# A change to a kernel

A Trainium2 kernel in Tile. Each change is traced through the code before it is run; then its result is given, and at the end why.

## The inputs

From the reference program:

~~~python
D_MODEL = 1024
BATCH = 1
SEQ = 512
DEPTH = 1
HEAD_DIM = 64
A_HEADS = 8
A_Q_RANK = 256
A_V_LATENT = 128
IDX_HEADS = 8
IDX_DIM = 64
B_HEADS = 8
D_FF = 2816
MAX_TOPK = 256
Q_BLOCK = 128
ROPE_THETA = 10000.0
EPS = 1e-6
A_WIDTH = A_HEADS * HEAD_DIM
B_WIDTH = B_HEADS * HEAD_DIM
IN_SPLITS = (A_Q_RANK, HEAD_DIM, A_V_LATENT, IDX_DIM, IDX_HEADS,
             B_WIDTH, B_WIDTH, B_WIDTH, D_MODEL, D_MODEL)
IN_COLS = sum(IN_SPLITS)
CHUNK = 64
D_MIX = D_MODEL
M_HEADS = 4
M_WIDTH = D_MIX // 2
M_HEAD_DIM = M_WIDTH // M_HEADS
CONV_WIDTH = 4
A_HEADS_2 = 4
A_WIDTH_2 = D_MIX - M_WIDTH
A_HEAD_DIM = A_WIDTH_2 // A_HEADS_2
A_QK_DIM = A_HEAD_DIM // 2
IN_SIZES = (2 * M_WIDTH, M_WIDTH, M_WIDTH, M_HEADS, M_HEADS, A_WIDTH_2, A_WIDTH_2, A_WIDTH_2)
IN_COLS_2 = sum(IN_SIZES)
IN_SPLITS_2 = tuple(int(s) for s in np.cumsum(IN_SIZES)[:-1])
N_GROUPS = 4
EXPERTS_PER_GROUP = 8
N_EXPERTS = N_GROUPS * EXPERTS_PER_GROUP
TOP_K = 2
D_EXPERT = D_MODEL // 2
def setup_inputs(seed=0):
    out = dict(first_inputs(seed))
    for name, value in second_inputs(seed + 1).items():
        if name != "x":
            out[name + "_2"] = value
    return out
def setup_inputs(seed=0):
    import zlib
    import numpy as np
    out = dict(_drawn_inputs(seed))
    spreads = {}
    factors = {'g_cq': 3.033,
     'g_q_a': 5.344,
     'g_k_a': 6.546,
     'g_ffn2': 3.176,
     'norm1_w_2': 2.833,
     'b_igate_2': 64.0,
     'conv_b_2': 37.592,
     'm_norm_w_2': 40.44,
     'q_norm_w_2': 5.538,
     'k_norm_w_2': 5.764,
     'lambda_k1_2': 64.0,
     'a_norm_w_2': 33.112,
     'b_group_2': 29.056,
     'b_expert_2': 39.336,
     'norm2_w_2': 8.0}
    for name, (base, spread) in spreads.items():
        noise = np.random.default_rng([zlib.crc32(name.encode()), seed]).standard_normal(out[name].shape)
        drawn = base * np.exp(spread * noise) if base else spread * noise
        out[name] = __import__('jax').numpy.asarray(drawn.astype(out[name].dtype))
    for name, factor in factors.items():
        out[name] = (out[name] * factor).astype(out[name].dtype)
    return out
~~~

## The kernel

This version passes the check below. Parts that the changes do not touch are left out, as marked.

~~~python
from contextlib import ExitStack
import numpy as np
import concourse.bass as bass
from concourse import mybir
F32 = mybir.dt.float32
F32R = mybir.dt.float32r
BF = mybir.dt.bfloat16
I32 = mybir.dt.int32
AF = mybir.ActivationFunctionType
OP = mybir.AluOpType
AX = mybir.AxisListType
PSUM = bass.MemoryType.PSUM
T = 512
D = 1024
ND = 8
FF = 2816
NFF = 22
EPS = 1e-6
NEG = -1.0e30
TWO_PI = 2.0 * np.pi
PART = (0, 1, 2, 1)
OFF = (0, 0, 0, 384)
# ... lines 23 to 29 stand in the diff
        self.at, self.parts, self.n = {}, [], 0
    def add(self, name, a):
        a = np.asarray(a)
        self.at[name] = (self.n, a.shape[1])
        self.parts.append(a)
# ... lines 35 to 62 left out
    c.add("slots", np.tile(np.arange(64, dtype=f), (128, 1)))
# ... lines 64 to 83 left out
    c.add("q_norm", np.tile(i["q_norm_w_2"][0], 2)[:, None])
    c.add("k_norm", np.tile(i["k_norm_w_2"][0], 2)[:, None])
# ... lines 86 to 92 left out
def blocks(w):
    K, M = w.shape
    return w.reshape(K // 128, 128, M // 128, 128).transpose(1, 2, 0, 3).reshape(128, M // 128, K // 128, 128)
def rows(w):
    K, M = w.shape
    return w.reshape(K // 128, 128, M).transpose(1, 0, 2).reshape(128, K * M // 128)
def pad(w, m=128):
    return np.concatenate([w, np.zeros((w.shape[0], m - w.shape[1]), w.dtype)], 1)
def flat(a):
    return a.reshape(128, -1)
# ... lines 103 to 108 stand in the diff
    w = i["w_in"][0]
    o = np.cumsum([0, 256, 64, 128, 64, 8, 512, 512, 512, 1024, 1024])
    part = [w[:, o[n]:o[n + 1]] for n in range(10)]
# ... lines 112 to 126 stand in the diff
    assert n * CH == a.shape[1]
    return np.ascontiguousarray(a.reshape(128, n, CH).transpose(1, 0, 2))
def pack_moe(g, u, d):
    E = g.shape[0]
# ... lines 131 to 151 left out
class Stream:
# ... lines 153 to 155 left out
        self.raw, self.hl = {}, {}
# ... lines 157 to 162 left out
            t = self.k.p_raw.tile([128, CH], F32, name="raw")
            self.k.nc.sync.dma_start(t, self.ap[n])
            self.raw[n] = t
    def split(self, m):
        n, c = divmod(m * SP, CH)
        if n < self.n:
            nc, r = self.k.nc, self.raw[n][:, c:c + SP]
            h = self.k.p_wh.tile([128, SP], F32R, name="wh")
            l = self.k.p_wl.tile([128, SP], F32R, name="wl")
            with self.k.hp():
                nc.scalar.copy(h, r)
                nc.vector.tensor_sub(l, r, h.bitcast(F32))
            self.hl[m] = (h, l)
            if c + SP == CH:
                self.raw.pop(n)
                self.dma()
# ... lines 179 to 188 left out
class Kernel:
# ... lines 190 to 192 left out
        self.c_n = 0
    def pool(self, ctx, name, bufs, **k):
        return ctx.enter_context(self.tc.tile_pool(name=name, bufs=bufs, **k))
    def hp(self, off=4000):
        return self.tc.high_priority(offset=off)
    def con(self, name, lo=0, n=None):
        o, w = self.cat[name]
        return self.c_con[:, o + lo:o + (w if n is None else lo + n)]
# ... lines 201 to 203 left out
    def vec(self, name, j=0, n=1):
        o, _ = self.vat[name]
        return self.c_vec[:, o + j:o + j + n]
# ... lines 207 to 209 left out
    def build(self):
        nc, aps = self.nc, self.aps
        with ExitStack() as ctx:
            P = lambda n, b=1, **k: self.pool(ctx, n, b, **k)
# ... lines 214 to 228 stand in the diff
                    self.mixer1("g_ffn2")
                if self.upto > 2:
# ... lines 231 to 239 left out
    def begin(self):
        nc, aps = self.nc, self.aps
        self.c_con = self.p_con.tile([128, aps["con"].shape[1]], F32, name="c_con")
        self.c_vec = self.p_con.tile([128, aps["vec"].shape[1]], F32, name="c_vec")
# ... lines 244 to 255 left out
        self.ident = self.con("ident")
        self.ones = self.con("ones")
        self.norm_begin("g_ffn1")
        for d in range(ND):
            self.norm_split(d)
        for d in range(ND):
# ... lines 262 to 271 stand in the diff
    def mm(self):
        return self.p_mm.tile([128, T], F32, name="mm", tag="mm")
    def at(self, shape=None):
        return self.p_at.tile(shape or [128, T], F32, name="at", tag="at")
# ... lines 276 to 283 stand in the diff
        n = len(xh)
        for k in range(n):
            h, l = self.stream.take()
            mm(p, h, xh[k], start=(k == 0), stop=False)
            mm(p, h, xl[k], start=False, stop=False)
            mm(p, l, xh[k], start=False, stop=(k == n - 1))
# ... lines 290 to 296 stand in the diff
                t = slice(b * 128, b * 128 + 128)
                mm(pv[b], self.xh[k][:, t], wh, start=(k == 0), stop=False)
                mm(pv[b], self.xh[k][:, t], wl, start=False, stop=False)
# ... lines 300 to 308 stand in the diff
    def rsqrt(self, out, v):
        m = self.mhalf if len(v.shape) == 2 else self.mhalf[:, :, None]
        self.nc.gpsimd.tensor_tensor(out, v, m.to_broadcast(list(v.shape)), op=OP.pow)
    def bcast(self, *c):
        p = self.at()
        m = 128 // len(c)
        for b in range(4):
            for e, x in enumerate(c):
                self.nc.tensor.matmul(p[m * e:m * e + m, b * 128:b * 128 + 128], x[:, b:b + 1].to_broadcast([128, m]), self.ident,
                                      start=True, stop=True)
        return p
    def sums(self, out, sq, rhs=None, rows=128):
        rhs = self.ones[:, :1] if rhs is None else rhs
        for b in range(4):
            self.nc.tensor.matmul(out[:, b], sq[:rows, b * 128:b * 128 + 128], rhs[:rows], start=True, stop=True)
    def norm_begin(self, g):
        self.g = g
        self.xh, self.xl = [None] * ND, [None] * ND
        self.acc = self.p_s1.tile([128, T], F32, name="acc")
# ... lines 328 to 334 stand in the diff
    def norm_square(self, d):
        nc = self.nc
        x = self.xT[d]
# ... lines 338 to 344 stand in the diff
        nc = self.nc
        with self.hp(100):
            p = self.at([128, 4, 1])
            self.sums(p, self.acc)
# ... lines 349 to 352 left out
            if rows:
                pb = self.bcast(self.rs)
                self.rsb = self.p_s1.tile([128, T], F32, name="rsb")
                nc.scalar.copy(self.rsb, pb)
    def residual(self, d, p, s, nxt):
# ... lines 358 to 362 left out
        elif nxt:
            if d == 0:
                self.norm_begin(nxt)
# ... lines 366 to 371 stand in the diff
        for j in range(NFF):
            pg = self.dense(xh, xl)
# ... lines 374 to 396 stand in the diff
        nc.vector.tensor_copy(a, pi)
        nc.vector.tensor_scalar(a, a, self.con("invf"), None, op0=OP.mult)
        magic = float(1.5 * 2 ** 23)
# ... lines 400 to 402 left out
        for out, quarter in ((self.rsn, 0.0), (self.rc, 0.25)):
# ... lines 404 to 410 left out
            if quarter:
                nc.vector.tensor_scalar(r, r, float(np.pi / 2), None, op0=OP.add)
# ... lines 413 to 425 stand in the diff
    def _mixer1(self, nxt):
# ... lines 427 to 440 stand in the diff
            ch.append(h)
            cl.append(l)
            sq = self.wk()
            nc.scalar.activation(sq, p, AF.Square)
# ... lines 445 to 450 left out
        rs2 = one([128, 4], "rs2")
# ... lines 452 to 454 left out
        nc.vector.tensor_scalar(v, v, EPS, None, op0=OP.add)
# ... lines 456 to 461 left out
        sq = self.wk()
        nc.scalar.activation(sq[:64], p[:64], AF.Square)
        kraw = self.wk()
        nc.scalar.activation(kraw, p, AF.Copy, scale=self.vec("g_k"))
        pst = self.at([128, 4, 1])
        self.sums(pst, sq, rows=64)
        fk = one([128, 4], "fk")
        nc.vector.scalar_tensor_tensor(fk, pst[:, :, 0], 1.0 / 64, rs2, op0=OP.mult, op1=OP.mult)
# ... lines 470 to 476 stand in the diff
        nc.scalar.copy(kx[:64], kk[64:])
        nc.scalar.copy(kx[64:], kk[:64])
        self.dump("kk", kk)
        p = self.dense(self.xh, self.xl)
        wr = self.wk()
        nc.scalar.copy(wr[:8], p[:8])
        pt = self.at([128, 4, 8])
# ... lines 484 to 489 left out
        p = self.dense(self.xh, self.xl)
        vr = self.wk()
        nc.scalar.copy(vr, p)
# ... lines 493 to 507 stand in the diff
            nc.scalar.activation(sq, p, AF.Square)
# ... lines 509 to 521 stand in the diff
            for h in range(8):
                r0 = 64 * (h % 2)
                k_ = kk if h % 2 else kx
                p = self.at()
                nc.tensor.matmul(p[:, :n], qi[h // 2][r0:r0 + 64, b * 128:b * 128 + 128], k_[r0:r0 + 64, :n], start=True, stop=True)
                r = self.wk()
                nc.scalar.activation(r[:, :n], p[:, :n], AF.Relu)
                if h == 0:
                    nc.vector.tensor_scalar(s, r[:, :n], wt[:, b, h:h + 1], None, op0=OP.mult)
# ... lines 531 to 615 stand in the diff
        xs = []
        for b in range(4):
# ... lines 618 to 624 stand in the diff
        nc.vector.scalar_tensor_tensor(mx[:, 1], mx[:, 0], -1.0, f, op0=OP.mult, op1=OP.mult)
        for b in range(4):
            n = 128 * b + 128
            nc.scalar.activation(xs[b][:, :n], xs[b][:, :n], AF.Exp, bias=mx[:, 1, b:b + 1], scale=f[:, b:b + 1],
                                 accum_out=mx[:, 2, b:b + 1])
        r = self.small([128, 4], "rsum")
        nc.vector.reciprocal(r, mx[:, 2])
# ... lines 632 to 643 stand in the diff
        o = self.at()
# ... lines 645 to 677 stand in the diff
            nc.vector.tensor_tensor_reduce(out=lv[:, 2 * j], in0=lv[:, 2 * j], in1=lv[:, 2 * j + 1], scale=1.0, scalar=0.0,
                                           op0=OP.mult, op1=OP.add, accum_out=ls[:, j:j + 1])
        nc.scalar.activation(ls[:, :2], ls[:, :2], AF.Exp)
        nlam = one([128, 1], "nlam")
# ... lines 682 to 688 stand in the diff
        self.norm_end()
# ... lines 690 to 696 stand in the diff
        nc.vector.tensor_scalar(lf, lf, self.vec("b_gate", 1)[0:4], None, op0=OP.add)
        nc.scalar.activation(t1, lf, AF.Abs)
        nc.scalar.activation(t1, t1, AF.Exp, scale=-1.0)
        nc.scalar.activation(t1, t1, AF.Ln, bias=1.0)
# ... lines 701 to 705 left out
        nc.vector.tensor_tensor_scan(m, lf, gi, 0.0, OP.add, OP.max)
        fl = self.wk(p=4)
        one4 = self.ones[0:4]
        for b in range(4):
# ... lines 710 to 716 stand in the diff
        for b in range(4):
            nc.tensor.transpose(pt[:, b], gt[:, b * 128:b * 128 + 128], self.ident[:64, :64])
        em = one([128, 4, 4], "em")
        nc.scalar.activation(em, pt[:, :, 32:36], AF.Exp, scale=-1.0)
        bt = one([128, 4, 4, 4], "bt")
        nc.vector.tensor_copy(bt.rearrange("p i b h -> p (i b) h")[:, 0:16:5], pt[:, :, 0:4])
        pd = self.at([128, 4, 4])
        for h in range(4):
            mm(pd[:, :, h], self.con("sel", 128 * h, 128)[0:4], fl[:, 127:512:128], start=True, stop=True)
# ... lines 726 to 746 stand in the diff
            nc.vector.scalar_tensor_tensor(y[:, s:], x[:, :T - s], self.vec(f"conv{3 - s}", j), y[:, s:], op0=OP.mult, op1=OP.add)
        nc.scalar.activation(y, y, AF.Silu)
        return y
# ... lines 750 to 845 stand in the diff
            self.w_r = self.p_con.tile([128, ND, 36], F32, name="w_r")
            nc.scalar.dma_start(self.w_r, self.aps["w_r"])
            self.b_r = self.p_con.tile([128, 36], F32, name="b_r")
            nc.scalar.dma_start(self.b_r, self.aps["b_r"].to_broadcast([128, 36]))
# ... lines 850 to 856 stand in the diff
        nc = self.nc
        s = [128, 4, n]
        m, o, t = self.one([128, 4], "fm"), self.one(s, "fo"), self.one([128, 4], "ft")
# ... lines 860 to 865 left out
    def moe(self, st):
        nc = self.nc
        self.p_one = self.pool(st, "one3", 1)
# ... lines 869 to 872 left out
        self.p_we = self.pool(st, "wexp", NW, reuse_waits="tile")
# ... lines 874 to 891 left out
    def route(self):
        nc = self.nc
        mm = nc.tensor.matmul
        one = self.one
        self.norm_end(rows=False)
# ... lines 897 to 899 left out
        pt = self.at([128, 4, 36])
# ... lines 901 to 905 left out
        s1, s4, s8 = [128, 4], [128, 4, 4], [128, 4, 8]
# ... lines 907 to 933 left out
        W, A = one(full, "W"), one(full, "A")
# ... lines 935 to 944 left out
        tri = one([128, 256], "tri", BF)
        nc.vector.tensor_copy(tri[:, :128], self.con2("before"))
# ... lines 947 to 959 left out
    def token_rows(self):
# ... lines 961 to 966 left out
        for half in range(2):
            o = slice(512 * half, 512 * half + 512)
            for b in range(4):
                pt = self.at()
# ... lines 971 to 977 left out
    def gather(self, g):
        nc = self.nc
        mm = nc.tensor.matmul
        P = []
# ... lines 982 to 984 left out
            nc.vector.tensor_tensor(t, self.con2("slots")[:, None, :].to_broadcast(s),
                                    self.pos[:, b, 8 * g:8 * g + 8, None].to_broadcast(s), op=OP.is_equal)
# ... lines 987 to 996 left out
        self.P, self.xe = P, xt
    def experts(self, pr, j):
        nc = self.nc
        mm = nc.tensor.matmul
        o = slice(128 * j, 128 * j + 128)
        P, xt = [t[:, o] for t in self.P], [t[:, o] for t in self.xe]
        w = lambda kind, half, e: self.we[pr, kind, half, e]
        pq = self.at()
# ... lines 1005 to 1026 left out
        pt = self.at()
# ... lines 1028 to 1039 left out
        ol = self.p_o.tile([128, D], F32R, name="ol")
# ... lines 1041 to 1071 left out
    def _overflow(self, why):
        nc = self.nc
        mm = nc.tensor.matmul
        sm = self.one
        s32 = [128, 32]
        sel, t32, c = sm(s32, "o_sel"), sm(s32, "o_t"), sm([128, 8], "o_c")
# ... lines 1078 to 1083 left out
        nc.vector.scalar_tensor_tensor(self.nb, sel, 64.0, self.nb, op0=OP.mult, op1=OP.add)
# ... lines 1085 to 1089 left out
        sp = [mybir.EngineType.SP]
        pr = nc.values_load(i2[0:1, 0:1], engines=sp, min_val=0, max_val=15, skip_runtime_bounds_check_because=why)
# ... lines 1092 to 1105 left out
        P = []
        for b in range(4):
            t = self.p_sel.tile([128, 8, 64], F32R, name=f"P{b}", bufs=2).rearrange("p e s -> p (e s)")[:, :64]
            nc.vector.tensor_scalar(t, self.con2("slots"), pe[:, b:b + 1], None, op0=OP.is_equal)
            P.append(t)
        pq = self.at()
# ... lines 1112 to 1140 left out
        pt = self.at([128, 4, 64])
# ... lines 1142 to 1151 left out
        ol = self.p_o.tile([128, D], F32R, name="ol")
# ... lines 1153 to 1179 left out
~~~

## The check

Each version is built for the chip and then run in the instruction-level simulator with its race detector on. The run must end, and the outputs must be finite and agree with the reference within bounds. A version can fail by a data race, a semaphore race, a deadlock, NaN or inf, wrong values, a read of memory that it has not written, or a refusal by the build. The simulator fills memory that was never written with NaN and refuses most reads of bytes that still belong to an earlier tile. Tile gives a tile its slot at its first write; tiles of one tag take their slots in the order in which the code first writes them, while other ready work may be reordered; a deadlock over slots is found when the kernel is built.

## Change 1, to the kernel above

~~~diff
--- before.py
+++ after.py
@@ -23,7 +23,6 @@
 WIDE = (512, 512, 256)
 CH = 1024
 SP = 512
-NU = 66
 NW = 7
 class Consts:
     def __init__(self):
@@ -103,6 +102,14 @@
 def pack_ffn(g, u, d):
     gu = np.stack([blocks(g), blocks(u)], 2)
     return [flat(gu), flat(blocks(d))]
+def gate_order(ga, gb, ob, oa):
+    g = [x[:, d] for d in range(ND) for x in (ga, gb)]
+    s, n = g[:6], 6
+    for d in range(ND):
+        m = max(n, min(16, 2 * d + 4))
+        s += g[n:m] + [ob[:, d], oa[:, d]]
+        n = m
+    return [flat(x) for x in s]
 def pack_stream(i):
     s = []
     s += pack_ffn(i["w1_gate"][0], i["w1_up"][0], i["w1_down"][0])
@@ -112,15 +119,14 @@
     c_q, k_a, v_a, k_idx, w_idx, q_b, k_b, v_b, ga, gb = part
     s += [flat(blocks(c_q)), flat(blocks(np.concatenate([k_a, k_idx], 1))), flat(blocks(pad(w_idx))), flat(blocks(v_a))]
     s += [flat(blocks(i["w_q_idx"][0])), flat(blocks(i["w_uq_a"][0])), rows(v_b)]
-    s += [flat(np.stack([blocks(q_b), blocks(k_b)], 2)), flat(blocks(ga)), flat(blocks(gb))]
-    s += [flat(np.concatenate([blocks(x) for x in (i["w_o_b"][0], i["w_o_a"][0])], 2))]
+    s += [flat(np.stack([blocks(q_b), blocks(k_b)], 2)), *gate_order(blocks(ga), blocks(gb), blocks(i["w_o_b"][0]), blocks(i["w_o_a"][0]))]
     s += [flat(blocks(i["w_out"][0]))]
     s += pack_ffn(i["w2_gate"][0], i["w2_up"][0], i["w2_down"][0])
     w = i["w_in_2"][0]
     o = np.cumsum([0, 512, 512, 512, 512, 4, 4, 512, 512, 512])
     mq, mk, mv, mo, mi, mf, aq, ak, av = [w[:, o[n]:o[n + 1]] for n in range(9)]
     s += [flat(blocks(pad(np.concatenate([pad(mi, 32), mf], 1)))), rows(mv)]
-    s += [flat(np.stack([blocks(x) for x in (mq, mk, mo)], 2)), rows(av)]
+    s += [rows(av), flat(np.stack([blocks(x) for x in (mq, mk, mo)], 2))]
     s += [flat(np.stack([blocks(aq), blocks(ak)], 2)), flat(blocks(i["w_out_2"][0]))]
     a = np.concatenate(s, 1)
     n = a.shape[1] // CH
@@ -214,15 +220,17 @@
             self.p_con = P("con")
             self.p_x = P("xres")
             self.p_mm = P("psmm", 2, space=PSUM)
-            self.p_at = P("psat", 6, space=PSUM)
-            self.p_wk = P("wk", 6)
+            self.p_z = P("psz", 4, space=PSUM)
+            self.p_at = P("psat", 2, space=PSUM)
+            self.p_wd = P("wd", 3)
+            self.p_wk = P("wk", 4)
             self.p_sm = P("small", 2)
             self.p_s1 = P("single")
             with ExitStack() as st:
                 self.p_raw = self.pool(st, "raw", 3)
                 self.p_wh = self.pool(st, "wh", 4)
                 self.p_wl = self.pool(st, "wl", 4)
-                self.p_u = self.pool(st, "u", NU)
+                self.p_xs = self.pool(st, "xs", 16)
                 self.begin()
                 self.ffn("g_mix")
                 if self.upto > 1:
@@ -262,10 +270,18 @@
             self.norm_square(d)
     def wk(self, n=T, dt=F32, p=128):
         return self.p_wk.tile([p, n], dt, name="wk", tag="wk")
-    def u(self, dt=F32):
-        return self.p_u.tile([128, T], dt, name="u", tag="u")
-    def tri(self):
-        return [self.u() for _ in range(3)]
+    def phase(self, c, **tags):
+        self.p_t = {k: self.pool(c, k + str(self.count()), n, reuse_waits="tile") for k, n in tags.items()}
+        self.p_one = self.pool(c, f"one{self.count()}", 1, reuse_waits="tile")
+    def count(self):
+        self.c_n += 1
+        return self.c_n
+    def t(self, tag, dt=F32):
+        return self.p_t[tag].tile([128, T], dt, name=tag, tag=tag)
+    def wd(self):
+        return self.p_wd.tile([128, T], F32, name="wd", tag="wd")
+    def z(self, shape=None):
+        return self.p_z.tile(shape or [128, T], F32, name="z", tag="z")
     def part(self, t, i, c0=0, c1=None):
         c1 = T - 128 * i if c1 is None else c1
         return t[PART[i]][:, OFF[i] + c0:OFF[i] + c1]
@@ -276,8 +292,12 @@
     def small(self, shape, tag, dt=F32):
         return self.p_sm.tile(shape, dt, name=tag, tag=tag)
     def one(self, shape, name, dt=F32):
-        self.c_n += 1
-        return self.p_one.tile(shape, dt, name=f"{name}_{self.c_n}")
+        return self.p_one.tile(shape, dt, name=f"{name}_{self.count()}")
+    def wave(self, jobs):
+        for t in range(max(i + len(j) for i, j in enumerate(jobs))):
+            for i, j in enumerate(jobs):
+                if 0 <= t - i < len(j):
+                    j[t - i]()
     def dense(self, xh, xl):
         p = self.mm()
         mm = self.nc.tensor.matmul
@@ -290,7 +310,7 @@
         return p
     def tokens(self, outs):
         mm = self.nc.tensor.matmul
-        pv = [self.at() for b in range(4)]
+        pv = [self.z() for b in range(4)]
         for k in range(ND):
             wh, wl = self.stream.take(512)
             for b in range(4):
@@ -300,9 +320,9 @@
                 mm(pv[b], self.xl[k][:, t], wh, start=False, stop=(k == 7))
         for b in range(4):
             self.nc.scalar.activation(outs[b], pv[b], AF.Copy, scale=self.rs[:, b:b + 1])
-    def split(self, x, low="vector"):
-        nc = self.nc
-        h, l = self.u(F32R), self.u(F32R)
+    def split(self, x, tag, low="vector"):
+        nc = self.nc
+        h, l = self.t(tag, F32R), self.t(tag, F32R)
         nc.scalar.copy(h, x)
         getattr(nc, low).tensor_sub(l, x, h.bitcast(F32))
         return h, l
@@ -328,7 +348,7 @@
     def norm_split(self, d):
         nc = self.nc
         x, g = self.xT[d], self.vec(self.g, d)
-        h, l = self.u(F32R), self.u(F32R)
+        h, l = [self.p_xs.tile([128, T], F32R, name="xs", tag="xs") for _ in range(2)]
         nc.scalar.activation(h, x, AF.Copy, scale=g)
         nc.vector.scalar_tensor_tensor(l, x, g, h.bitcast(F32), op0=OP.mult, op1=OP.subtract)
         self.xh[d], self.xl[d] = h, l
@@ -338,7 +358,7 @@
         if d == 0:
             nc.scalar.activation(self.acc, x, AF.Square)
         else:
-            sq = self.wk()
+            sq = self.wd()
             nc.scalar.activation(sq, x, AF.Square)
             nc.gpsimd.tensor_add(self.acc, self.acc, sq)
     def norm_end(self, rows=True):
@@ -366,6 +386,10 @@
             self.norm_split(d)
             self.norm_square(d)
     def ffn(self, nxt):
+        with ExitStack() as c:
+            self.phase(c, hid=44)
+            self._ffn(nxt)
+    def _ffn(self, nxt):
         nc = self.nc
         hh, hl = [], []
         xh, xl = self.xh, self.xl
@@ -374,23 +398,23 @@
             if j == 0:
                 self.norm_end()
             pu = self.dense(xh, xl)
-            t, s, u = self.wk(), self.wk(), self.wk()
+            t, s, u = self.wd(), self.wk(), self.wk()
             nc.vector.tensor_mul(t, pg, self.rsb)
             nc.scalar.activation(s, t, AF.Silu)
             nc.vector.tensor_mul(u, pu, self.rsb)
             nc.gpsimd.tensor_mul(u, s, u)
-            h, l = self.split(u, "gpsimd")
+            h, l = self.split(u, "hid", "gpsimd")
             hh.append(h)
             hl.append(l)
         for d in range(ND):
             self.residual(d, self.dense(hh, hl), 0.5, nxt)
     def mixer1(self, nxt):
         with ExitStack() as c:
-            self.p_one = self.pool(c, "one1", 1)
+            self.phase(c, A=8, B=16, G=6, Y=8, qk=4)
             self._mixer1(nxt)
     def rope_tables(self):
         nc = self.nc
-        self.rc, self.rsn = self.u(), self.u()
+        self.rc, self.rsn = self.t("B"), self.t("B")
         pi = self.p_wk.tile([128, T], I32, name="wk", tag="wk")
         nc.scalar.dma_start(pi, self.aps["pos"].to_broadcast([128, T]))
         a = self.wk()
@@ -413,13 +437,12 @@
             nc.vector.tensor_scalar(r, r, 3.1415925, -3.1415925, op0=OP.min, op1=OP.max)
             nc.scalar.activation(out, r, AF.Sin)
         nc.vector.tensor_scalar(self.rsn, self.rsn, self.con("sgn"), None, op0=OP.mult)
-    def rope(self, x, out=None):
+    def rope(self, x, out):
         nc = self.nc
         p = self.at()
         nc.tensor.matmul(p, self.con("perm"), x, start=True, stop=True)
         t = self.wk()
         nc.vector.tensor_mul(t, p, self.rsn)
-        out = out or self.u()
         nc.vector.tensor_mul(x, x, self.rc)
         nc.gpsimd.tensor_add(out, x, t)
         return out
@@ -427,14 +450,15 @@
         nc = self.nc
         one = self.one
         self.rope_tables()
-        wuv = self.u()
+        tile = lambda name: one([128, T], name)
+        wuv = tile("wuv")
         nc.scalar.dma_start(wuv, self.aps["w_uv"])
         ch, cl = [], []
         for j in range(2):
             p = self.dense(self.xh, self.xl)
             if j == 0:
                 self.norm_end()
-            h, l = self.u(F32R), self.u(F32R)
+            h, l = self.t("A", F32R), self.t("A", F32R)
             g = self.vec("g_cq", j)
             nc.scalar.activation(h, p, AF.Copy, scale=g)
             nc.vector.scalar_tensor_tensor(l, p, g, h.bitcast(F32), op0=OP.mult, op1=OP.subtract)
@@ -470,7 +494,7 @@
         nc.vector.tensor_scalar(fk, fk, EPS, None, op0=OP.add)
         self.rsqrt(fk, fk)
         nc.vector.tensor_mul(fk, fk, rs)
-        kk, kx = self.u(), self.u()
+        kk, kx = tile("kk"), tile("kx")
         kr = self.rope(kraw, self.wk())
         pb = self.bcast(fk, rs)
         nc.vector.tensor_mul(kk, pb, kr)
@@ -493,15 +517,15 @@
         pt = self.at([128, 4, 128])
         for b in range(4):
             nc.tensor.transpose(pt[:, b], vr[:, b * 128:b * 128 + 128], self.ident)
-        va = self.u()
+        va = tile("va")
         nc.vector.tensor_mul(va.rearrange("p (b c) -> p b c", b=4), pt, rs[:, :, None].to_broadcast([128, 4, 128]))
         qi, qa = [], []
         for j in range(4):
             p = self.dense(ch, cl)
             x = self.wk()
             nc.scalar.copy(x, p)
-            qi.append(self.rope(x))
-        pq = self.at([128, 4, 8])
+            qi.append(self.rope(x, self.t("A")))
+        pq = self.z([128, 4, 8])
         for j in range(4):
             p = self.dense(ch, cl)
             sq = self.wk()
@@ -509,13 +533,13 @@
             self.sums(pq[:, :, 2 * j:2 * j + 2], sq, self.con("halves"))
             x = self.wk()
             nc.scalar.activation(x, p, AF.Copy, scale=self.vec("g_q"))
-            qa.append(self.rope(x))
+            qa.append(self.rope(x, tile(f"qa{j}")))
         fq = one([128, 4, 8], "fq")
         nc.vector.scalar_tensor_tensor(fq, pq, 1.0 / 64, f2[:, :, None].to_broadcast([128, 4, 8]), op0=OP.mult, op1=OP.mult)
         nc.vector.tensor_scalar(fq, fq, EPS, None, op0=OP.add)
         self.rsqrt(fq, fq)
         nc.vector.scalar_tensor_tensor(fq, fq, 0.125, f[:, :, None].to_broadcast([128, 4, 8]), op0=OP.mult, op1=OP.mult)
-        sc = [None] + [self.u() for b in range(3)]
+        sc = [None] + [one([128, 128 * b + 128], f"score{b}") for b in (1, 2, 3)]
         for b in (3, 2, 1):
             n = 128 * b + 128
             s = sc[b][:, :n]
@@ -531,85 +555,98 @@
                 else:
                     nc.vector.scalar_tensor_tensor(s, r[:, :n], wt[:, b, h:h + 1], s, op0=OP.mult, op1=OP.add)
             nc.gpsimd.affine_select(s[:, n - 128:], s[:, n - 128:], [[-1, 128]], OP.is_ge, -3.0e38, base=0, channel_multiplier=1)
-        vb = [self.u() for b in range(4)]
+        vb = [self.t("B") for b in range(4)]
         self.tokens(vb)
-        yb = []
-        for hp in range(4):
-            q, k_ = self.u(), self.u()
-            p = self.dense(self.xh, self.xl)
-            nc.vector.scalar_tensor_tensor(q, p, 0.125, self.rsb, op0=OP.mult, op1=OP.mult)
-            p = self.dense(self.xh, self.xl)
-            nc.vector.tensor_mul(k_, p, self.rsb)
-            yb.append(self.stick_breaking(hp, q, k_, vb))
+        yb = [None] * 4
+        self.wave([self.stick_breaking(hp, vb, yb) for hp in range(4)])
         for b in (3, 2, 1):
-            s = sc[b][:, :128 * b + 128]
+            s = sc[b]
             for r in range(16):
                 m8 = self.small([128, 8], "m8")
                 nc.vector.max(m8, s)
                 nc.vector.match_replace(s, m8, s, -3.3e38)
             nc.vector.tensor_scalar(s, s, -3.2e38, NEG, op0=OP.is_gt, op1=OP.mult)
-        ya = [self.selected_attention(hp, qa[hp], kk, kx, va, fq, sc, wuv) for hp in range(4)]
-        gates = []
-        for j in range(16):
+        ya = [None] * 4
+        self.wave([self.selected_attention(h, qa[h // 2], kk, kx, va, fq, sc, wuv, ya) for h in range(8)])
+        def gate():
             p = self.dense(self.xh, self.xl)
-            g = self.u()
-            nc.vector.tensor_mul(g, p, self.rsb)
-            gates.append(g)
+            g = self.t("G")
+            with self.hp():
+                nc.vector.tensor_mul(g, p, self.rsb)
+            return g
+        gates = [gate() for j in range(6)]
         mh, ml = [], []
         for d in range(ND):
-            gb, ga = gates[8 + d], gates[d]
+            while len(gates) < min(16, 2 * d + 4):
+                gates.append(gate())
+            ga, gb = gates[2 * d:2 * d + 2]
             for y, g in ((yb, gb), (ya, ga)):
                 nc.scalar.activation(g, g, AF.Sigmoid)
                 o = self.dense([x[0] for x in y], [x[1] for x in y])
                 nc.vector.tensor_mul(g, o, g)
             nc.gpsimd.tensor_add(ga, ga, gb)
-            h, l = self.split(ga, "gpsimd")
+            h, l = self.split(ga, "B", "gpsimd")
             mh.append(h)
             ml.append(l)
         for d in range(ND):
             self.residual(d, self.dense(mh, ml), 1.0, nxt)
-    def strict(self, t, op):
-        for i in range(4):
+    def strict(self, t, op, blocks=range(4)):
+        for i in blocks:
             v = self.part(t, i, 0, 128)
             self.nc.gpsimd.affine_select(v, v, [[1, 128]], op, 0.0, base=0, channel_multiplier=-1)
-    def stick_breaking(self, hp, q, k_, vb):
+    def stick_breaking(self, hp, vb, yb):
         nc = self.nc
         mm = nc.tensor.matmul
-        at = []
-        for e in range(2):
+        qk, at = [], []
+        def project():
+            for f in (0.125, 1.0):
+                p = self.dense(self.xh, self.xl)
+                t = self.t("qk")
+                with self.hp():
+                    nc.vector.scalar_tensor_tensor(t, p, f, self.rsb, op0=OP.mult, op1=OP.mult)
+                qk.append(t)
+        def head(e):
+            q, k_ = qk
             r0 = 64 * e
-            z = [self.at() for _ in range(3)]
-            for i in range(4):
-                mm(self.part(z, i), k_[r0:r0 + 64, i * 128:i * 128 + 128], q[r0:r0 + 64, i * 128:], start=(i != 3), stop=True,
-                   skip_group_check=True)
-            sp = self.tri()
-            for j in range(3):
-                s = sp[j][:, :WIDE[j]]
-                nc.scalar.activation(s, z[j][:, :WIDE[j]], AF.Abs)
-                nc.scalar.activation(s, s, AF.Exp, scale=-1.0)
+            z, sp = [None] * 3, [None] * 3
+            for j in (1, 2, 0):
+                z[j] = self.z()
+                sp[j] = self.t("B")
+                for i in range(4):
+                    if PART[i] == j:
+                        mm(self.part(z, i), k_[r0:r0 + 64, i * 128:i * 128 + 128], q[r0:r0 + 64, i * 128:], start=(i != 3),
+                           stop=True, skip_group_check=True)
+                s, x = sp[j][:, :WIDE[j]], z[j][:, :WIDE[j]]
+                nc.vector.tensor_scalar(s, x, 80.0, None, op0=OP.min)
+                nc.scalar.activation(s, s, AF.Exp)
                 nc.scalar.activation(s, s, AF.Ln, bias=1.0)
-                nc.vector.scalar_tensor_tensor(s, z[j][:, :WIDE[j]], 0.0, s, op0=OP.max, op1=OP.add)
-            self.strict(sp, OP.is_gt)
-            s1 = self.wk(256)
+                nc.vector.tensor_tensor(s, x, s, op=OP.max)
+                self.strict(sp, OP.is_gt, [i for i in range(4) if PART[i] == j])
+            s1, s0 = self.wk(256), self.wk(384)
             nc.gpsimd.tensor_copy(s1[:, :128], self.part(sp, 2, 0, 128))
             nc.gpsimd.tensor_add(s1[:, 128:], self.part(sp, 2, 128), self.part(sp, 3))
-            s0 = self.wk(384)
             nc.gpsimd.tensor_copy(s0[:, :128], self.part(sp, 1, 0, 128))
             nc.gpsimd.tensor_add(s0[:, 128:], self.part(sp, 1, 128), s1)
+            for i in (3, 1, 2, 0):
+                mm(self.part(z, i), self.con("negtri"), self.part(sp, i), start=False, stop=True, skip_group_check=True)
+                if i < 3:
+                    mm(self.part(z, i, 128), self.con("negones"), (s0, s1, self.part(sp, 3))[i], start=False, stop=True,
+                       skip_group_check=True)
+            for j in (1, 2, 0):
+                nc.scalar.activation(sp[j][:, :WIDE[j]], z[j][:, :WIDE[j]], AF.Exp)
+                self.strict(sp, OP.is_gt, [i for i in range(4) if PART[i] == j])
+            at.append(sp)
+        def values():
+            o = self.at()
             for i in range(4):
-                mm(self.part(z, i), self.con("negtri"), self.part(sp, i), start=False, stop=True, skip_group_check=True)
-            for i, s in ((0, s0), (1, s1), (2, self.part(sp, 3))):
-                mm(self.part(z, i, 128), self.con("negones"), s, start=False, stop=True, skip_group_check=True)
-            for j in range(3):
-                nc.scalar.activation(sp[j][:, :WIDE[j]], z[j][:, :WIDE[j]], AF.Exp)
-            self.strict(sp, OP.is_gt)
-            at.append(sp)
-        o = self.at()
-        for i in range(4):
-            for e in range(2):
-                h = 2 * hp + e
-                mm(o[64 * e:64 * e + 64, i * 128:], vb[i][:, h * 64:h * 64 + 64], self.part(at[e], i), start=(i == 0), stop=(i == 3))
-        return self.split(o)
+                for e in range(2):
+                    h = 2 * hp + e
+                    mm(o[64 * e:64 * e + 64, i * 128:], vb[i][:, h * 64:h * 64 + 64], self.part(at[e], i), start=(i == 0), stop=(i == 3))
+            yb[hp] = self.split(o, "Y")
+        def heads():
+            head(0)
+            head(1)
+        return [project, heads, values]
     def soft_rows(self, q, k_, r0, mask, f):
         nc = self.nc
         mx = self.small([128, 3, 4], "mx")
@@ -618,7 +655,7 @@
             n = 128 * b + 128
             p = self.at()
             nc.tensor.matmul(p[:, :n], q[r0:r0 + 64, b * 128:b * 128 + 128], k_[r0:r0 + 64, :n], start=True, stop=True)
-            x = self.u()
+            x = self.t("B")
             nc.vector.tensor_tensor_reduce(out=x[:, :n], in0=p[:, :n], in1=mask(b), scale=1.0, scalar=-3.4e38,
                                            op0=OP.add, op1=OP.max, accum_out=mx[:, 0, b:b + 1])
             xs.append(x)
@@ -632,12 +669,15 @@
         return xs, r
     def turn(self, xs):
         nc = self.nc
-        pt = [self.at() for _ in range(3)]
-        for i in range(4):
-            for b in range(i, 4):
-                nc.tensor.transpose(self.part(pt, i, 128 * (b - i), 128 * (b - i) + 128), xs[b][:, i * 128:i * 128 + 128], self.ident)
-        out = self.tri()
-        for j in range(3):
+        pt, out = [None] * 3, [None] * 3
+        for j in (0, 1, 2):
+            pt[j] = self.z()
+            out[j] = self.t("B")
+            for i in range(4):
+                if PART[i] == j:
+                    for b in range(i, 4):
+                        nc.tensor.transpose(self.part(pt, i, 128 * (b - i), 128 * (b - i) + 128), xs[b][:, i * 128:i * 128 + 128],
+                                            self.ident)
             nc.scalar.copy(out[j][:, :WIDE[j]], pt[j][:, :WIDE[j]])
         return out
     def weigh(self, v, c, a):
@@ -645,33 +685,41 @@
         for i in range(4):
             self.nc.tensor.matmul(o[:, i * 128:], v(i)[:, c:c + 128], self.part(a, i), start=(i == 0), stop=(i == 3))
         return o
-    def selected_attention(self, hp, qa, kk, kx, va, fq, sc, wuv):
-        nc = self.nc
-        ol = []
-        for e in range(2):
-            h = 2 * hp + e
-            mask = lambda b: self.con("causal") if b == 0 else sc[b][:, :128 * b + 128]
-            xs, r = self.soft_rows(qa, kx if e else kk, 64 * e, mask, fq[:, :, h])
+    def selected_attention(self, h, qa, kk, kx, va, fq, sc, wuv, ya):
+        nc = self.nc
+        e = h % 2
+        v = {}
+        def logits():
+            mask = lambda b: self.con("causal") if b == 0 else sc[b]
+            v["x"] = self.soft_rows(qa, kx if e else kk, 64 * e, mask, fq[:, :, h])
+        def turn():
+            xs, r = v["x"]
             for b in range(4):
                 n = 128 * b + 128
                 nc.vector.tensor_scalar(xs[b][:, :n], xs[b][:, :n], r[:, b:b + 1], None, op0=OP.mult)
-            o = self.weigh(lambda i: va[:, i * 128:i * 128 + 128], 0, self.turn(xs))
+            v["a"] = self.turn(xs)
+        def values():
+            o = self.weigh(lambda i: va[:, i * 128:i * 128 + 128], 0, v["a"])
             t = self.wk()
             nc.scalar.copy(t, o)
-            ol.append(t)
-        y = self.at()
-        for e in range(2):
-            nc.tensor.matmul(y[64 * e:64 * e + 64], wuv[:, (2 * hp + e) * 64:(2 * hp + e) * 64 + 64], ol[e], start=True, stop=True)
-        return self.split(y)
+            if e == 0:
+                self.ol = [t]
+                return
+            self.ol.append(t)
+            y = self.at()
+            for i in range(2):
+                nc.tensor.matmul(y[64 * i:64 * i + 64], wuv[:, (h - 1 + i) * 64:(h + i) * 64], self.ol[i], start=True, stop=True)
+            ya[h // 2] = self.split(y, "A")
+        return [logits, turn, values]
     def mixer2(self, nxt):
         with ExitStack() as c:
-            self.p_one = self.pool(c, "one2", 1)
+            self.phase(c, B=16, qk=4, sg=3, x=2, V=8, O=16)
             self._mixer2(nxt)
     def _mixer2(self, nxt):
         nc = self.nc
         mm = nc.tensor.matmul
         one = self.one
-        lv = self.wk(256).rearrange("p (a b) -> p a b", a=4)
+        lv = self.wd()[:, :256].rearrange("p (a b) -> p a b", a=4)
         nc.scalar.dma_start(lv.rearrange("p a b -> p (a b)"), self.aps["lam"].to_broadcast([128, 256]))
         ls = one([128, 4], "ls")
         for j in range(2):
@@ -682,7 +730,7 @@
         lam0 = 0.8 - 0.6
         nc.vector.tensor_sub(ls[:, 2:3], ls[:, 1:2], ls[:, 0:1])
         nc.vector.tensor_scalar(nlam, ls[:, 2:3], -lam0, None, op0=OP.add)
-        cmask = self.u()
+        cmask = one([128, T], "cmask")
         nc.vector.memset(cmask[:, :384], 0.0)
         nc.vector.tensor_copy(cmask[:, 384:], self.con("chunkmask"))
         p = self.dense(self.xh, self.xl)
@@ -690,7 +738,7 @@
         rs = self.rs
         rs2 = one([128, 4], "rs2")
         nc.vector.tensor_mul(rs2, rs, rs)
-        gi, lf, t1 = self.wk(p=4), self.wk(p=4), self.wk(p=4)
+        gi, lf, t1 = self.wk(p=4), self.wk(p=4), self.wd()[:4]
         nc.vector.tensor_mul(gi, p[0:4], self.rsb[0:4])
         nc.vector.tensor_scalar(gi, gi, self.vec("b_gate")[0:4], None, op0=OP.add)
         nc.vector.tensor_mul(lf, p[32:36], self.rsb[32:36])
@@ -710,7 +758,7 @@
             t = slice(b * 128, b * 128 + 128)
             nc.vector.tensor_tensor_scan(fl[:, t], one4, lf[:, t], 0.0, OP.mult, OP.add)
         nc.vector.tensor_sub(gt[0:4], gi, fl)
-        rr = self.u()[0:4]
+        rr = one([4, T], "rr")
         nc.scalar.copy(t1, m)
         nc.vector.tensor_sub(rr, fl, t1)
         pt = self.at([128, 4, 64])
@@ -726,21 +774,19 @@
         for i in range(4):
             for b in range(i + 1, 4):
                 nc.vector.tensor_add(bt[:, i, b], pd[:, b - 1], bt[:, i, b - 1])
-        mv = [self.u() for b in range(4)]
+        mv = [self.t("V") for b in range(4)]
         self.tokens(mv)
-        outs = []
-        for h in range(4):
-            outs.append(self.mlstm(h, mv, rr, bt, em))
-        av = [self.u() for b in range(4)]
+        av = [self.t("V") for b in range(4)]
         self.tokens(av)
-        for h in range(4):
-            outs.append(self.diff(h, av, rs2, nlam, cmask))
+        outs = [None] * 8
+        self.wave([self.mlstm(h, mv, rr, bt, em, outs) for h in range(4)]
+                  + [self.diff(h, av, rs2, nlam, cmask, outs) for h in range(4)])
         for d in range(ND):
             self.residual(d, self.dense([o[0] for o in outs], [o[1] for o in outs]), 1.0, nxt)
     def conv(self, j):
         nc = self.nc
         p = self.dense(self.xh, self.xl)
-        x, y = self.wk(), self.u()
+        x, y = self.wd(), self.t("qk")
         nc.vector.tensor_mul(x, p, self.rsb)
         nc.scalar.activation(y, x, AF.Identity, scale=self.vec("conv3", j), bias=self.vec("conv_b", j))
         for s in (1, 2, 3):
@@ -750,96 +796,114 @@
     def scaled(self, x, f, w):
         pb = self.bcast(f)
         self.nc.vector.scalar_tensor_tensor(x, pb, w, x, op0=OP.mult, op1=OP.mult)
-        return self.split(x, "gpsimd")
-    def mlstm(self, h, mv, rr, bt, em):
+        return self.split(x, "O", "gpsimd")
+    def mlstm(self, h, mv, rr, bt, em, outs):
         nc = self.nc
         mm = nc.tensor.matmul
-        q = self.conv(h)
-        k_ = self.conv(4 + h)
+        v = {}
+        def project():
+            v["q"] = self.conv(h)
+            v["k"] = self.conv(4 + h)
+            p = self.dense(self.xh, self.xl)
+            sg = v["sg"] = self.t("sg")
+            nc.vector.tensor_mul(sg, p, self.rsb)
+            nc.scalar.activation(sg, sg, AF.Sigmoid)
+        def weights():
+            rb = self.at()
+            mm(rb, self.con("sel", 128 * h, 128)[0:4], rr, start=True, stop=True)
+            e = v["e"] = [self.t("B") for _ in range(3)]
+            z = [None] * 3
+            for j in (0, 1, 2):
+                z[j] = self.z()
+                own = [i for i in range(4) if PART[i] == j]
+                for i in own:
+                    for b in range(i, 4):
+                        nc.scalar.activation(self.part(e, i, 128 * (b - i), 128 * (b - i) + 128), rb[:, b * 128:b * 128 + 128],
+                                             AF.Exp, bias=bt[:, i, b, h:h + 1])
+                    mm(self.part(z, i), v["k"][:, i * 128:i * 128 + 128], v["q"][:, i * 128:], start=(i != 3), stop=True,
+                       skip_group_check=True)
+                s = e[j][:, :WIDE[j]]
+                nc.vector.scalar_tensor_tensor(s, z[j][:, :WIDE[j]], float(128 ** -0.5), s, op0=OP.mult, op1=OP.mult)
+                self.strict(e, OP.is_ge, own)
+        def values():
+            e = v["e"]
+            su = self.wk()
+            nc.gpsimd.tensor_copy(su[:, :128], self.part(e, 0, 0, 128))
+            nc.gpsimd.tensor_add(su[:, 128:], self.part(e, 0, 128), self.part(e, 1))
+            nc.gpsimd.tensor_add(su[:, 256:], su[:, 256:], self.part(e, 2))
+            nc.gpsimd.tensor_add(su[:, 384:], su[:, 384:], self.part(e, 3))
+            num = self.weigh(lambda i: mv[i], 128 * h, e)
+            x = v["x"] = self.t("x")
+            nc.vector.tensor_mul(x, num, v["sg"])
+            sq = self.wk()
+            nc.scalar.activation(sq, x, AF.Square)
+            ps = self.at([128, 2, 4, 1])
+            self.sums(ps[:, 0], su)
+            self.sums(ps[:, 1], sq)
+            f = v["f"] = self.small([128, 4], "mf")
+            r = self.small([128, 4], "mr")
+            nc.scalar.activation(r, ps[:, 0, :, 0], AF.Abs)
+            nc.vector.tensor_max(r, r, em[:, :, h])
+            nc.vector.reciprocal(r, r)
+            nc.vector.scalar_tensor_tensor(f, ps[:, 1, :, 0], 1.0 / 128, r, op0=OP.mult, op1=OP.mult)
+            nc.vector.tensor_mul(f, f, r)
+            nc.vector.tensor_scalar(f, f, EPS, None, op0=OP.add)
+            self.rsqrt(f, f)
+            nc.vector.tensor_mul(f, f, r)
+        def out():
+            outs[h] = self.scaled(v["x"], v["f"], self.vec("m_norm"))
+        return [project, weights, values, out]
+    def qk_norm(self, w, rs2, scale):
+        nc = self.nc
         p = self.dense(self.xh, self.xl)
-        sg = self.u()
-        nc.vector.tensor_mul(sg, p, self.rsb)
-        nc.scalar.activation(sg, sg, AF.Sigmoid)
-        rb = self.at()
-        mm(rb, self.con("sel", 128 * h, 128)[0:4], rr, start=True, stop=True)
-        e = self.tri()
-        for i in range(4):
-            for b in range(i, 4):
-                nc.scalar.activation(self.part(e, i, 128 * (b - i), 128 * (b - i) + 128), rb[:, b * 128:b * 128 + 128], AF.Exp,
-                                     bias=bt[:, i, b, h:h + 1])
-        z = [self.at() for _ in range(3)]
-        for i in range(4):
-            mm(self.part(z, i), k_[:, i * 128:i * 128 + 128], q[:, i * 128:], start=(i != 3), stop=True, skip_group_check=True)
-        for j in range(3):
-            s = e[j][:, :WIDE[j]]
-            nc.vector.scalar_tensor_tensor(s, z[j][:, :WIDE[j]], float(128 ** -0.5), s, op0=OP.mult, op1=OP.mult)
-        self.strict(e, OP.is_ge)
-        su = self.wk()
-        nc.gpsimd.tensor_copy(su[:, :128], self.part(e, 0, 0, 128))
-        nc.gpsimd.tensor_add(su[:, 128:], self.part(e, 0, 128), self.part(e, 1))
-        nc.gpsimd.tensor_add(su[:, 256:], su[:, 256:], self.part(e, 2))
-        nc.gpsimd.tensor_add(su[:, 384:], su[:, 384:], self.part(e, 3))
-        num = self.weigh(lambda i: mv[i], 128 * h, e)
-        x = self.u()
-        nc.vector.tensor_mul(x, num, sg)
-        sq = self.wk()
-        nc.scalar.activation(sq, x, AF.Square)
-        ps = self.at([128, 2, 4, 1])
-        self.sums(ps[:, 0], su)
-        self.sums(ps[:, 1], sq)
-        f = self.small([128, 4], "mf")
-        r = self.small([128, 4], "mr")
-        nc.scalar.activation(r, ps[:, 0, :, 0], AF.Abs)
-        nc.vector.tensor_max(r, r, em[:, :, h])
-        nc.vector.reciprocal(r, r)
-        nc.vector.scalar_tensor_tensor(f, ps[:, 1, :, 0], 1.0 / 128, r, op0=OP.mult, op1=OP.mult)
-        nc.vector.tensor_mul(f, f, r)
-        nc.vector.tensor_scalar(f, f, EPS, None, op0=OP.add)
-        self.rsqrt(f, f)
-        nc.vector.tensor_mul(f, f, r)
-        return self.scaled(x, f, self.vec("m_norm"))
-    def qk_norm(self, w, rs2, scale):
-        nc = self.nc
-        p = self.dense(self.xh, self.xl)
-        sq = self.wk()
+        sq = self.wd()
         nc.scalar.activation(sq, p, AF.Square)
-        x = self.u()
+        x = self.t("qk")
         nc.scalar.activation(x, p, AF.Copy, scale=w)
         ps = self.at([128, 4, 2])
         self.sums(ps, sq, self.con("halves"))
-        f = self.small([128, 4, 2], "qkf")
+        f = self.small([128, 4, 2], f"qkf{scale}")
         bc = lambda t: t[:, :, None].to_broadcast([128, 4, 2])
         nc.vector.scalar_tensor_tensor(f, ps, 1.0 / 64, bc(rs2), op0=OP.mult, op1=OP.mult)
         nc.vector.tensor_scalar(f, f, EPS, None, op0=OP.add)
         self.rsqrt(f, f)
         nc.vector.scalar_tensor_tensor(f, f, scale, bc(self.rs), op0=OP.mult, op1=OP.mult)
         return x, f
-    def diff(self, h, av, rs2, nlam, cmask):
-        nc = self.nc
-        q, fq = self.qk_norm(self.vec("q_norm"), rs2, 0.125)
-        k_, fk = self.qk_norm(self.vec("k_norm"), rs2, 1.0)
-        pb = self.bcast(fk[:, :, 0], fk[:, :, 1])
-        nc.vector.tensor_mul(k_, pb, k_)
-        mask = lambda b: cmask[:, 384 - 128 * b:]
-        x0, r0 = self.soft_rows(q, k_, 0, mask, fq[:, :, 0])
-        x1, r1 = self.soft_rows(q, k_, 64, mask, fq[:, :, 1])
-        nc.vector.tensor_scalar(r1, r1, nlam, None, op0=OP.mult)
-        for b in range(4):
-            n = 128 * b + 128
-            nc.vector.tensor_scalar(x1[b][:, :n], x1[b][:, :n], r1[:, b:b + 1], None, op0=OP.mult)
-            nc.vector.scalar_tensor_tensor(x0[b][:, :n], x0[b][:, :n], r0[:, b:b + 1], x1[b][:, :n], op0=OP.mult, op1=OP.add)
-        o = self.weigh(lambda i: av[i], 128 * h, self.turn(x0))
-        sq = self.wk()
-        nc.scalar.activation(sq, o, AF.Square)
-        x = self.u()
-        nc.scalar.copy(x, o)
-        ps = self.at([128, 4, 1])
-        self.sums(ps, sq)
-        f = self.small([128, 4], "af")
-        nc.vector.tensor_scalar(f, ps[:, :, 0], 1.0 / 128, EPS, op0=OP.mult, op1=OP.add)
-        self.rsqrt(f, f)
-        nc.vector.tensor_scalar(f, f, float(1.0 - (0.8 - 0.6)), None, op0=OP.mult)
-        return self.scaled(x, f, self.vec("a_norm"))
+    def diff(self, h, av, rs2, nlam, cmask, outs):
+        nc = self.nc
+        v = {}
+        def project():
+            v["q"], v["fq"] = self.qk_norm(self.vec("q_norm"), rs2, 0.125)
+            k_, fk = self.qk_norm(self.vec("k_norm"), rs2, 1.0)
+            pb = self.bcast(fk[:, :, 0], fk[:, :, 1])
+            nc.vector.tensor_mul(k_, pb, k_)
+            v["k"] = k_
+        def logits():
+            mask = lambda b: cmask[:, 384 - 128 * b:]
+            v["x"] = [self.soft_rows(v["q"], v["k"], 64 * c, mask, v["fq"][:, :, c]) for c in range(2)]
+        def turn():
+            (x0, r0), (x1, r1) = v["x"]
+            nc.vector.tensor_scalar(r1, r1, nlam, None, op0=OP.mult)
+            for b in range(4):
+                n = 128 * b + 128
+                nc.vector.tensor_scalar(x1[b][:, :n], x1[b][:, :n], r1[:, b:b + 1], None, op0=OP.mult)
+                nc.vector.scalar_tensor_tensor(x0[b][:, :n], x0[b][:, :n], r0[:, b:b + 1], x1[b][:, :n], op0=OP.mult, op1=OP.add)
+            v["a"] = self.turn(x0)
+        def values():
+            o = self.weigh(lambda i: av[i], 128 * h, v["a"])
+            sq = self.wk()
+            nc.scalar.activation(sq, o, AF.Square)
+            x = v["o"] = self.t("x")
+            nc.scalar.copy(x, o)
+            ps = self.at([128, 4, 1])
+            self.sums(ps, sq)
+            f = v["f"] = self.small([128, 4], "mf")
+            nc.vector.tensor_scalar(f, ps[:, :, 0], 1.0 / 128, EPS, op0=OP.mult, op1=OP.add)
+            self.rsqrt(f, f)
+            nc.vector.tensor_scalar(f, f, float(1.0 - (0.8 - 0.6)), None, op0=OP.mult)
+        def out():
+            outs[4 + h] = self.scaled(v["o"], v["f"], self.vec("a_norm"))
+        return [project, logits, turn, values, out]
     def route_tile(self, d):
         nc = self.nc
         if d == 0:
@@ -850,7 +914,7 @@
             for j in range(ND):
                 nc.gpsimd.tensor_scalar(self.w_r[:, j], self.w_r[:, j], self.vec("norm2", j), None, op0=OP.mult)
             self.acc = self.p_s1.tile([128, T], F32, name="acc")
-            self.pr = self.at()
+            self.pr = self.z()
         self.norm_square(d)
         nc.tensor.matmul(self.pr[:36], self.w_r[:, d], self.xT[d], start=(d == 0), stop=(d == 7))
     def first(self, x, n):
~~~

### Trace

**Step 1. Inventory, in diff order.**
- `NU` is removed, and `gate_order` is added to the packer. The mixer 2 stream now has `rows(av)` before the q/k/o stack.
- PSUM was mm 2 + at 6; it becomes mm 2 + z 4 + at 2. `wk` goes from 6 to 4, `wd` 3 is new, `u` 66 goes and `xs` 16 comes.
- Helpers `phase`, `count`, `t`, `wd`, `z` and `wave` are new; `u` and `tri` go.
- `tokens` uses z, `split` takes a tag, norm squares use `wd`, and ffn has `hid=44`.
- Mixer 1 has A8 B16 G6 Y8 qk4 plus singles, exact-width scores and interleaved gates.
- `stick_breaking` gets a new softplus and new block order, and is staged. `turn` and `selected_attention` are staged.
- Mixer 2 has B16 qk4 sg3 x2 V8 O16, with both head kinds in one wave. `route_tile` puts `pr` in z.

**Step 2. Does the gate stream match its consumer?**
`g` alternates ga_d, gb_d. The packer emits g[0:6], and for d=0, m=max(6,4)=6, so only ob0, oa0. For d=1, m=6. For d=2, m=8, so g6, g7, ob2, oa2. For d=6, m=16; for d=7 nothing more. The kernel makes 6 gates, then `while len(gates) < min(16, 2 * d + 4)`, giving the same counts. `ga, gb = gates[2 * d:2 * d + 2]` and the (yb,gb) then (ya,ga) order match ob, oa. Each ob piece is 4 blocks of 128 columns. The order agrees throughout.

**Step 3. Is the mixer 2 stream in order?**
`tokens(mv)`, `tokens(av)`, then projects. In `wave`, job i does its first stage at t=i, so projects run 0..7: q,k,o for heads 0..3, then q,k for the diff heads. This matches the pack.

**Step 4. Can G or A run out?**
G: gate 6 is written at d=2 and needs a free slot; gate 0's last reader is the d=0 split, from earlier matmuls. A: four ch/cl tiles and four qi make 8; the eight ya tiles come after their last readers (the qa denses and the score matmuls). Y is four pairs. Each wait points backwards in the program.

**Step 5. B in mixer 1.**
rc and rsn take 2, vb 4, head pair 0 takes 6: 12 in all. At t=2, `values` of hp 0 precedes `heads` of hp 1, which needs 6. rc and rsn are dead after the last rope, so 4+6+6=16 fits even before hp 0 frees. In the attention wave each job holds 4 logits, then 3 turned; the turn of h precedes the logits of h+1. Mixing needs 8 splits (16 tiles) after all of those. No forward dependence is found.

**Step 6. Mixer 2 wave slots.**
At t=7: values of job 4 (frees 3), turn of 5 (8 live + 3), logits of 6 (8, after 5's eight have readers issued), project of 7. Each allocation waits only on earlier stages. sg: job i reads it at t=i+2, before the project of i+2 makes the fourth demand, so 3 suffice. x: `out` of i precedes `values` of i+1. qk: two per project, read one time step later, 4 slots. V 4+4, O 8 pairs. At the join, job 3 values at t=5 and job 4 logits at t=5 have 3 + 8 B tiles.

**Step 7. Small tags with two buffers.**
Diff logits leaves two `rsum` tiles for the turn at t+1, where `turn` of i is before `logits` of i+1. `qkf{scale}` has separate tags, so the long-lived fq has its own two slots. `mf` is read in `out` before the next `values`. All close.

**Step 8. wk at 4.**
The gate code of mixer 2 has gi, lf, fl and gt. The transposes read gt over 64 rows, and `em` reads columns 32:36 as the exponent of -m, so m appears to be rows 32:36 of gt; the allocating lines are left out. That makes exactly four, with t1 moved to wd. In selected attention, one `t` of an even head stays until the odd head; nothing in logits or turn takes wk. `self.ol` is set at h even and extended at h+1, the next values stage in order.

**Step 9. at at 2.**
`rb` is one. `num` is read before `ps`. `o` is copied before `y`. `pq`, which spans rope calls, moved to z. `pt` and `pd` are two. The expert code's at uses are left out, so its simultaneous count cannot be formed.

**Step 10. Stick-breaking accumulation.**
Bank j=1 holds i=1 (columns 0..383, start) then i=3 (384..511, no start). The Trainium skill's PSUM page says the starting matmul clears the whole bank's bits, so i=3 overwrites. j=2 and j=0 each start their own bank. Later adds find bits set. Tuple `(s0, s1, self.part(sp, 3))[i]`: widths 384, 256, 128 against z parts from 128: 384, 256, 128. z order 1,2,0 with 4 slots: the next head takes the fourth, then waits for the exp of bank 1, which needs only sp and s tiles. Separate banks per tile keep Vector and PE apart under dependencies.

**Step 11. Softplus.**
s = min(x,80), exp at most about 5.5e34, finite. For x=-5, ln(1+e^-5) exceeds x. `tensor_tensor(s, x, s)` has one PSUM input. The values are right for moderate x, and the exp cannot overflow.

**Step 12. Partial blocks written before reads?**
In `mlstm.weights`, j=1 activates parts 1 and 3 before the 512-wide product; j=2 covers 256. `turn` j=1 transposes i=1 (b=1..3) and i=3 (b=3), 512 columns. Exact-width scores are read at full width n, all written. `cmask` is written on 0..511.

**Step 13. Two sums in one bank.**
`ps[:, 0]` and `ps[:, 1]` are single started matmuls; a start clears bits, not data. They survive.

**Step 14. Space.**
PSUM: 2+4+2=8 banks. SBUF before: 66 u + 6 wk = 72 tiles of 2 KiB. Mixer 1 now: 16+42+3+4=65, plus wuv, kk, kx, va, four qa = 73, plus scores 1024+1536+2048 B = 2.25 tiles, so 75.25: growth of 6656 B. Mixer 2: 16+49+7+2=74. ffn: 16+44+7=67. Printed fixed parts: raw 12288, wh 8192, wl 8192, acc and rsb 4096; xres probably 16384. With 154112 B that is 203264 B, leaving about 9.3 KiB of about 208 KiB for constants, w_r (1152 B) and small tiles. Printed constant names suggest about 5 to 6 KiB. The full constant table is left out, so this does not close exactly, but it appears to fit.

**Step 15. Name and phase changes.**
`self.phase` sets `p_t` before any `self.t`. xs is 16, rewritten by `norm_split` only after all readers of the old xh (gates, projections) are issued. `pr` in z is held only once the mixer's z users are issued.

**Step 16. Weighing.**
No fault is established. The residual risks are the SBUF total and unseen uses of the two-slot `at` pool. The riskiest new access is the reuse of B across wave stages, closed by the ascending loop in `wave`, which issues each older job's later stage first. The version is expected to pass.

Verdict before the run: it passes the check (chance of passing: 77 in 100).

### Result

The version passed the check.

## Why change 1 passed

A near version deadlocked:

~~~text
DeadlockException: Deadlock detected!
Tile wk_8944 (needed by I-8945, InstTensorScalarPtr from kernel.py::759) is waiting for a slot of tag 'wk' (without tag= or offset=, a tile's tag is its name) of pool 'wk' (bufs=4); all of that tag's slots are held by wk_8929, wk_8930, wk_8931, wk_8941.
Tile z_9592 (needed by I-9596, InstMatmult from kernel.py::823) is waiting for a slot of tag 'z' (without tag= or offset=, a tile's tag is its name) of pool 'psz' (bufs=4); all of that tag's slots are held by z_9398, z_9406, z_9416, z_9584.
[cut]
~~~

From that version to this one:

~~~diff
--- before.py
+++ after.py
@@ -739,5 +739,5 @@
         rs2 = one([128, 4], "rs2")
         nc.vector.tensor_mul(rs2, rs, rs)
-        gi, lf, t1 = self.wk(p=4), self.wk(p=4), self.wk(p=4)
+        gi, lf, t1 = self.wk(p=4), self.wk(p=4), self.wd()[:4]
         nc.vector.tensor_mul(gi, p[0:4], self.rsb[0:4])
         nc.vector.tensor_scalar(gi, gi, self.vec("b_gate")[0:4], None, op0=OP.add)
~~~

The narrow place is the gate block of mixer 2 after `wk` shrinks from 6 slots to 4. Four row tiles must coexist: `gi` and `lf` feed the scans, `gt` holds rows read by the transposes, and `fl` is written by the last scan. `t1` also stays live, because `nc.scalar.copy(t1, m)` and `nc.vector.tensor_sub(rr, fl, t1)` come after that scan. The line `gi, lf, t1 = self.wk(p=4), self.wk(p=4), self.wd()[:4]` moves `t1` to the three-slot `wd`, so `wk` carries exactly four.

The near version took `t1` from `wk`. The message has I-8945 waiting for `wk_8944` while `wk_8929`, `wk_8930`, `wk_8931` and `wk_8941` hold the tag. By the hunk headers line 759 is the scan that writes `fl`, so the waiter is `fl`. The holders are likely `gi`, `lf`, `t1` and `gt`; the message gives no variable names, and the allocation of `gt` is left out. `t1` cannot be released before `fl` exists, so the cycle closes. The waiting `z` tile is likely a consequence.

The deciding rule is a count: tiles live together must not exceed the slots of their tag. It comes from the code and the message. The kernel before the change also took `t1` from `wk`; its `P("wk", 6)` protected it. The build stopped the near version, so no program reached a chip.

The trace in hindsight. The forecast was right. Step 8 decided it: `gi`, `lf`, `fl` and `gt` make four, with `t1` in `wd`. Step 6 is false where it says "before the project of i+2 makes the fourth demand": counting from job i, project i+2 makes the third demand for `sg`, and i+3 the fourth; three slots still suffice. Step 16 named reuse of `B` as riskiest, while the near version broke on `wk`. Steps 8, 9 and 14 rested partly on left-out lines: the allocation of `gt`, the expert code's `at` uses, and the constant table. The pass settles that slots and space suffice at build.

To carry over. When a shared tag loses slots, count the tiles live together in every block that uses it, short preparatory blocks included, and follow each scratch tile to its last write and read.
